# A change to a kernel

A Trainium2 kernel in Tile. Each change is traced through the code before it is run; then its result is given, and at the end why.

## The inputs

From the reference program:

~~~python
D_MODEL = 1024
BATCH = 1
SEQ = 512
DEPTH = 1
N_META = 16
D_FF = 2816
RET_HEADS = 4
RET_DK = 256
RET_DV = 512
RET_CHUNK = 128
ATT_HEADS = 8
ATT_DH = 128
IDX_HEADS = 8
IDX_DH = 64
TOPK_MAX = 256
DSA_QBLOCK = 32
ROPE_THETA = 10000.0
EPS = 1e-6
RET_QK = RET_HEADS * RET_DK
RET_V = RET_HEADS * RET_DV
ATT_W = ATT_HEADS * ATT_DH
IDX_Q = IDX_HEADS * IDX_DH
IN_SPLITS = (RET_QK, RET_QK, RET_V, RET_V, ATT_W, ATT_W, ATT_W, IDX_Q, IDX_DH, IDX_HEADS, D_MODEL, D_MODEL)
D_IN = sum(IN_SPLITS)
kernel_name = 'hybrid_retention_dsa_macaron'
_drawn_inputs = setup_inputs
def setup_inputs(seed: int = 0) -> dict:
    key = jax.random.key(seed)
    ks = jax.random.split(key, 16)
    f32 = jnp.float32
    def dense(k, fan_in, fan_out):
        return jax.random.normal(k, (DEPTH, fan_in, fan_out), f32) * fan_in ** -0.5
    def gain(k, shape):
        return 1.0 + 0.02 * jax.random.normal(k, shape, f32)
    return {
        'x': jax.random.normal(ks[0], (BATCH, SEQ, D_MODEL), f32),
        'meta_tokens': jax.random.normal(ks[1], (N_META, D_MODEL), f32),
        'ffn1_norm': gain(ks[2], (DEPTH, D_MODEL)),
        'ffn1_w_gate': dense(ks[3], D_MODEL, D_FF),
        'ffn1_w_up': dense(ks[4], D_MODEL, D_FF),
        'ffn1_w_down': dense(ks[5], D_FF, D_MODEL),
        'mix_norm': gain(ks[6], (DEPTH, D_MODEL)),
        'w_in': dense(ks[7], D_MODEL, D_IN),
        'w_ret_out': dense(ks[8], RET_V, D_MODEL),
        'w_att_out': dense(ks[9], ATT_W, D_MODEL),
        'w_mix_out': dense(ks[10], D_MODEL, D_MODEL),
        'ffn2_norm': gain(ks[11], (DEPTH, D_MODEL)),
        'ffn2_w_gate': dense(ks[12], D_MODEL, D_FF),
        'ffn2_w_up': dense(ks[13], D_MODEL, D_FF),
        'ffn2_w_down': dense(ks[14], D_FF, D_MODEL),
        'final_norm': gain(ks[15], (D_MODEL,)),
    }
def setup_inputs(seed=0):
    import zlib
    import numpy as np
    out = dict(_drawn_inputs(seed))
    spreads = {}
    factors = {'ffn1_norm': 5.001, 'mix_norm': 3.563, 'ffn2_norm': 7.467, 'final_norm': 2.86}
    for name, (base, spread) in spreads.items():
        noise = np.random.default_rng([zlib.crc32(name.encode()), seed]).standard_normal(out[name].shape)
        drawn = base * np.exp(spread * noise) if base else spread * noise
        out[name] = __import__('jax').numpy.asarray(drawn.astype(out[name].dtype))
    for name, factor in factors.items():
        out[name] = (out[name] * factor).astype(out[name].dtype)
    return out
~~~

## The kernel

This version passes the check below. Parts that the changes do not touch are left out, as marked.

~~~python
import math
from contextlib import ExitStack
import numpy as np
import concourse.bass as bass
import concourse.tile as tile
from concourse import mybir
from concourse.masks import make_identity
from concourse._compat import with_exitstack
F32 = mybir.dt.float32
F32R = mybir.dt.float32r
AF = mybir.ActivationFunctionType
ALU = mybir.AluOpType
PSUM = bass.MemoryType.PSUM
DRAM = bass.MemoryType.DRAM
P = 128
D = 1024
KD = D // P
S = 512
# ... lines 19 to 68 left out
def kernel_body(ctx: ExitStack, tc: tile.TileContext, x, meta, g1, wg1, wu1, wd1, gm,
# ... lines 70 to 77 left out
    def pool(name, bufs=1, space=None, side=None):
# ... lines 79 to 82 left out
    cpool = ctx.enter_context(tc.tile_pool(name="cpool", bufs=1))
# ... lines 84 to 92 left out
    mhalf = cpool.tile([P, 5], F32, name="mhalf")
    nc.gpsimd.memset(mhalf, -0.5)
# ... lines 95 to 184 left out
    def rstd_of(col, n, dim, dst, sp, psum, tail):
        nb = -(-n // P)
        ms = sp.tile([P, 5], F32, tag="ms", name="ms", bufs=2)
        nc.vector.tensor_scalar(ms[:, :nb], col[:, :nb], 1.0 / dim, EPS, ALU.mult, ALU.add)
        r = sp.tile([P, 5], F32, tag="rcol", name="rcol", bufs=2)
        nc.gpsimd.tensor_tensor(r[:, :nb], ms[:, :nb], mhalf[:, :nb], ALU.pow)
# ... lines 191 to 201 left out
        for c0 in range(0, n, S):
            cs = slice(c0, min(c0 + S, n))
            for i, part in enumerate((hi, lo)):
                nc.tensor.matmul(ps[:, cs], ones_r, part[:, cs], start=i == 0, stop=i == 1)
# ... lines 206 to 286 left out
    class Sevens:
# ... lines 288 to 293 left out
        def room(self, name):
# ... lines 295 to 334 left out
        def add_t(self, n, a, b):
            self.ts[n] = self.room(("g", "st")[n % 2 == 0])
# ... lines 337 to 407 left out
        def pair_steps(self, f, soon):
            d, th = {}, self.th
            def take_gate(i, ps, other):
                if i == 0:
                    d["g"], d["st"] = self.room("g"), self.room("st")
# ... lines 413 to 421 left out
            def take_up(i, ps, other):
                if i == 0:
                    d["u"] = self.room("g")
# ... lines 425 to 453 left out
    if True:
# ... lines 455 to 551 left out
        with tc.manual_schedule(engines={mybir.EngineType.PE, mybir.EngineType.Activation, mybir.EngineType.DVE}):
            pss = [pair_tile("psg"), pair_tile("psg")]
            keep_busy(10)
            nc.scalar.activation(junk[:, :4], mhalf[:, :4], AF.Square)
# ... lines 556 to 650 left out
        with tc.manual_schedule(engines=BUSY):
# ... lines 652 to 654 left out
            part = halves(psus[1])[0]
            mm3(part[:1], w1, xs, KD)
# ... lines 657 to 659 left out
            mm3(part[1:], w1, xs, KD)
# ... lines 661 to 880 left out
        def enter_mixer():
# ... lines 882 to 887 left out
            tp["make"] = lambda: room("tmp")[:, :T]
            dv["norm"] = rstd_steps(late["s"], T, D, late["R"], fp, lambda: mm_tile("psn"))
            dv["q"], dv["s"] = (place(t) for t in ("s2", "s1"))
        def room(name):
            return dv["pool"].tile([P, 1024], F32, tag="rm", name=name, bufs=4)
# ... lines 893 to 921 left out
        def add_ts(n, a, b):
            ts[n] = room("ts").rearrange("p (k t) -> p k t", k=4)
# ... lines 924 to 998 left out
        def rope_ops(at, cols):
            a, b = (p[0].bitcast(F32) for p in at)
            cs, sn = (t[:, cols] for t in tables)
            t1, t2 = (room("rope")[:, : cols.stop - cols.start] for _ in range(2))
# ... lines 1003 to 1019 left out
        class Values:
# ... lines 1021 to 1054 left out
            def last_tokens(self):
# ... lines 1056 to 1062 left out
                r = room("rest")[:, : 4 * P]
# ... lines 1064 to 1070 left out
            def steps(self, nxt, beside):
# ... lines 1072 to 1074 left out
                def step(i):
# ... lines 1076 to 1080 left out
                    def run(w, lower):
# ... lines 1082 to 1097 left out
                        if i in (1, 5, 7):
                            d[i] = room("part")
# ... lines 1100 to 1111 left out
                        if i == 13:
                            r = room("part")
# ... lines 1114 to 1121 left out
        def gate_step(c0, i):
# ... lines 1123 to 1125 left out
            def run(w, lower):
# ... lines 1127 to 1129 left out
                t = room("gate")[:, :S]
# ... lines 1131 to 1252 left out
    def place_tails(i):
        for r, part in ((0, 0), (32, 0), (64, 1)):
            nc.gpsimd.dma_start(tp["v"][r : r + NM].bitcast(F32).rearrange("q (c d) -> q c d", c=4),
                                vd[i, part].rearrange("(c q) d -> q c d", q=32)[:NM])
# ... lines 1257 to 1324 left out
    if True:
        TT = nc.vector.tensor_tensor
        heads = [dict(t=[], sg=[], o=[]) for _ in range(RH)]
# ... lines 1328 to 1434 left out
        def weighted(ps, vb, prob):
            for kb in range(4):
                vh, vl = (part[:, kb * P : (kb + 1) * P] for part in vb[:2])
# ... lines 1438 to 1441 left out
        def weigh(h, c):
# ... lines 1443 to 1451 left out
            TT(t, ps, d["sg"][c], ALU.mult)
# ... lines 1453 to 1457 left out
        def silu(h, ps):
            sg = rt.tile([P, S], F32, tag="sg", name="sg", bufs=4)
            nc.scalar.activation(sg, ps, AF.Silu)
            heads[h]["sg"].append(sg)
        def norm_sums(h):
# ... lines 1463 to 1466 left out
            ms = rt.tile([P, 5], F32, tag="ms", name="ms", bufs=2)
            nc.vector.tensor_scalar(ms[:, :4], col[:, :4], 1.0 / DV, EPS, ALU.mult, ALU.add)
            r = d["rcol"] = rt.tile([P, 5], F32, tag="rcol", name="rcol", bufs=2)
            nc.gpsimd.tensor_tensor(r[:, :4], ms[:, :4], mhalf[:, :4], ALU.pow)
# ... lines 1471 to 1477 left out
        def norm_all(h):
            d = heads[h]
            ps = sm_tile("psn")
            for i, part in enumerate(d["diag"]):
                nc.tensor.matmul(ps, ones_r, part, start=i == 0, stop=i == 1)
# ... lines 1483 to 1676 left out
        def keep_gate(ps):
            t = rt.tile([P, S], F32, tag="sg", name="gate", bufs=4)
# ... lines 1679 to 1807 left out
    def out_tile_goes_on(w, ps, k):
        mm3([(ps, slice(0, S))], [part[:, k:] for part in w], lambda _: ao_parts[k], 1, False, True, True)
# ... lines 1810 to 2023 left out
                    lower()
                    lower()
                    pending.insert(0, taken)
                fetch(h)
                if h == 1:
                    values_raw(5)
                if h == 2:
                    values_parts(5)
                if h == 4:
                    place_tails(5)
            def out_step(i, w, lower):
                if i == 2:
                    out_ = weigh_v(AH - 1)
                    for a in psats:
                        out_tile_goes_on(*a, KD - 2)
                    out_()()
                    for a in psats:
                        out_tile_goes_on(*a, KD - 1)
                    ps = sm_tile("psat")
                    mm3([(ps, slice(0, S))], w, lambda k: ao_parts[k], KD)
                    psats.append((w, ps))
                    return
                catch_up()
                ps = sm_tile("psat") if i else mm_tile("psat")[:, :S]
                mm3([(ps, slice(0, S))], w, lambda k: ao_parts[k], KD - 2, onto=True)
                psats.append((w, ps))
                if i == 0:
                    lower()
                    lower()
                for low in come_back(((0, 1), (2, 3))[i]):
                    low()
            at_step.update({"first": first_step, "query": query_step, "key": key_step, "gate": gate_step_,
                            "scored gate": scored_gate, "weighed gate": weighed_gate, "out": out_step})
            vs = []
            place_tails(4)
            with tc.manual_schedule(engines=BUSY):
                for _ in pipe:
                    pass
        mo_cols, mo_first = Cols(w_mo, 0, KD), []
        mgs = ExitStack()
        mgp = mgs.enter_context(pool("mgp", 1, side="right"))
        mg = []
        with pool("ou") as ou:
            tp.update(pool=ou, bufs=3)
            for c in range(2):
                t = ou.tile([P, S], F32, tag="gate", name="gate", bufs=1)
                nc.scalar.dma_start(t, gd[c])
                gate_acc(c, t)
            for c in range(KD):
                if c < len(psats):
                    ps = psats[c][1]
                else:
                    raw_pinned[:] = [True]
                    w = ao_cols.next()
                    ps = sm_tile("psat")
                    mm3([(ps, slice(0, S))], w, lambda k: ao_parts[k], KD)
                    if c == KD - 1:
                        mo_first += [mo_cols.next() for _ in range(2)]
                t = ou.tile([P, S], F32, tag="sa", name="sa", bufs=3)
                nc.scalar.dma_start(t, gd[KD + c])
                nc.vector.scalar_tensor_tensor(t, t, 1.0, ps, ALU.add, ALU.mult)
                if c in doubled:
                    nc.vector.tensor_tensor(t, t, acc_r[c], ALU.add)
                else:
                    nc.vector.scalar_tensor_tensor(t, t, 0.5, acc_r[c], ALU.mult, ALU.add)
                mh = mgp.tile([P, S], F32R, tag=f"mh{c}", name="mh")
                ml = mgp.tile([P, S], F32R, tag=f"ml{c}", name="ml")
                if c in doubled:
                    nc.scalar.activation(mh, t, AF.Copy, scale=0.5)
                    nc.vector.scalar_tensor_tensor(ml, t, 0.5, mh.bitcast(F32), ALU.mult, ALU.subtract)
                else:
                    split(t, mh, ml)
                mg.append((mh, ml))
    rtabs.close()
    f1s.close()
    units_on = ExitStack()
    f2w = units_on.enter_context(pool("f2w"))
    f2 = {}
    ssum3 = block_room("R")
    def pair_of(tag):
# ... lines 2104 to 2111 stand in the diff
        return lambda: pool_order(lo, src, accum_op=ALU.add)
    def parts(v, odd=False, how=in_two):
        if odd:
            hi, lo = (f2["odd"].tile([P, 2, S], F32R, tag=t, name=t, bufs=2) for t in ("dhi", "dlo"))
        else:
            hi, lo = (wpool.tile([P, 1024 + WPAD], F32R, tag=t, name=t, bufs=3)[:, :1024].rearrange("p (k c) -> p k c", k=2)
                      for t in ("whi", "wlo"))
        return hi, lo, how(v, hi, lo)
    def by_token(v):
        return v.rearrange("p (q x) -> p q x", x=32)
    class Unit:
        PRODUCTS = [("11", "B11", "X"), ("12", "B21", "Z"), ("s2", "T2", "X"), ("s1", "T1", "Y"),
                    ("21", "T3", "X"), ("12", "B22", "Y"), ("22", "T4", "X")]
        LOADS = {4: (("11", 0),), 5: (("21", 0),), 6: (("11", 2),), 7: (("22", 0), ("12", 0)), 8: (("21", 2),),
                 10: (("12", 2),), 11: (("22", 2),)}
        SUMS = {1: ((1, 2),), 2: ((3, 0),), 4: ((4, 0),), 5: ((3, 2),), 7: ((4, 2),)}
        FIRST_SUMS = {1: ((1, 2),), 3: ((3, 0),), 5: ((4, 0), (3, 2)), 7: ((4, 2),)}
        SPLITS = {0: ((2, 1), (4, 1)), 1: ((2, 0),), 2: ((1, 0), (1, 1)), 4: ((3, 0), (3, 1)), 7: ((4, 0),)}
        def __init__(self, u, prev):
            self.u, self.prev, self.q, self.d = u, prev, {}, {}
        def source(self, n, j):
            r0 = (int(n[1]) - 1) * 4 * P + j * P
            w = (wg2, wu2)[int(n[0]) - 1]
            return w[r0 : r0 + 2 * P, self.u * S : (self.u + 1) * S].rearrange("(k p) c -> p k c", p=P)
        def load(self, n, j, how=nc.sync.dma_start):
            if (n, j) not in self.q:
                self.q[n, j] = self.room(n, j)
            how(self.q[n, j], self.source(n, j))
        def room(self, n, j):
            if self.u in (1, 3) and (n, j) in (("12", 0), ("21", 0)):
                return f2["extra"][:, int(n[0]) - 1]
            return pair_of(f"w{n}{j}")
        def added_load(self, j):
            t = self.q["s1", j] = pair_of(f"s1{j}")
            in_order(t, self.source("21", j))
            pool_order(t, self.source("22", j), accum_op=ALU.add)
        def sums(self, n, j):
            q, TT = self.q, nc.vector.tensor_tensor
            if n == 0:
                q["s1", j] = pair_of(f"s1{j}")
                TT(q["s1", j], q["21", j], q["22", j], ALU.add)
            elif n == 1:
                q["s2", j] = pair_of(f"s2{j}")
                TT(q["s2", j], q["s1", j], q["11", j], ALU.subtract)
            elif n == 3:
                TT(q["21", j], q["11", j], q["21", j], ALU.subtract)
            else:
                TT(q["12", j], q["12", j], q["s2", j], ALU.subtract)
        def tokens(self, name, k, t):
            ts = slice(t * P, (t + 1) * P)
            if name[0] == "T":
                return [p[:, int(name[1]) - 1, k, ts] for p in f2["tt"]]
            k, t = k + 4 * (name[1] == "2"), t + 2 * (name[2] == "2")
            return [p[:, t * P : (t + 1) * P] for p in xs(k)]
        def is_far(self, i):
            return i % 2 == 0 and (self.u > 0 or i in (6, 8, 10))
        def ahead(self, i):
            if not self.is_far(i):
                return 3
            return 5 if self.u else 4
        def upper(self, i):
            v = self.q[self.PRODUCTS[i // 2][0], i % 2 * 2]
            return parts(v, i % 2 == 1 and (self.u > 0 or i > 1), (in_two, in_two_by_pool)[self.is_far(i)])
        def run(self, i, w, lower):
            d = self.d
            _, name, bank_ = self.PRODUCTS[i // 2]
            j, onto = i % 2 * 2, i // 2 in (2, 4, 5, 6)
            if i in (0, 2, 6):
                d[bank_] = mm2(f"psv{bank_}").rearrange("p (t c) -> p t c", t=2)
            for n, which in enumerate(((0, 1), (2,)) if self.is_far(i) else ((0, 1, 2),)):
                for t in range(2):
                    for k in range(2):
                        xh, xl = self.tokens(name, j + k, t)
                        for m in which:
                            a, b = ((xh, w[0]), (xl, w[0]), (xh, w[1]))[m]
                            nc.tensor.matmul(d[bank_][:, t], a, b[:, k, :], start=not onto and j + k + m == 0,
                                             stop=j + k == 3 and m == 2, skip_group_check=onto)
                    if n == 0 and t == 0:
                        lower()
            self.behind(i)
# ... lines 2192 to 2198 stand in the diff
                    TT(d[frm], d[bank_], d[frm], ALU.add)
                if i == at + 1 and at != 9:
                    self.silu(d[frm], 2 * (at == 11))
            if i == 13:
                self.scale(1, d[7], d[5])
            if p:
                p.finish(i)
            else:
                if i == 0:
                    token_sums(KD - 1)
# ... lines 2209 to 2215 stand in the diff
                                             AF.Copy)
                if i == 3:
                    norm_column()
                if i == 6:
                    self.load("22", 0)
                    self.load("22", 2)
            for n, j in (self.SUMS if p else self.FIRST_SUMS).get(i, ()):
                if p and n == 1:
                    self.sums(0, j)
                self.sums(n, j)
            nxt = self.next
            if nxt:
                for n, j in self.LOADS.get(i, ()):
                    nxt.load(n, j)
                if i in (11, 12):
                    nxt.sums(i - 11, 0)
            else:
                for g in {4: (0,), 6: (1,), 7: (2, 3)}.get(i, ()):
                    load_last(g)
        def silu(self, t, b0):
            for b in range(2):
                nc.scalar.activation(t[:, b], t[:, b], AF.Silu, scale=f2["r"][:, b0 + b : b0 + b + 1])
        def new_h(self):
            self.d["H"] = f2["room"].tile([P, 4, 512], F32, tag="H", name="H")
        def scale(self, half, up, sg):
            if "H" not in self.d:
                self.new_h()
            out = self.d["H"][:, 2 * half : 2 * half + 2, :].rearrange("p w (q b x) -> p (w q) b x", b=2, x=32)
            for b in range(2):
                r = f2["r"][:, 2 * half + b : 2 * half + b + 1]
# ... lines 2246 to 2252 stand in the diff
        def leave(self, n):
            z = self.d["z", n]
            for a in range(4):
                pool_order(hx[self.u, 2 * n : 2 * n + 2].rearrange("o k (m x) (a r) -> a x (o k m) r", x=32, a=4)[a],
                           z[32 * a : 32 * a + 32].rearrange("x o (q r) -> x (o q) r", r=64))
        def finish(self, i):
            H, sub = self.d.get("H"), lambda *a: nc.vector.tensor_tensor(*a, ALU.subtract)
            if i == 0:
                self.scale(0, self.d["X"], self.d[1])
            elif i == 6 and self.u:
                sub(H[:, 0::2], H[:, 2:4], H[:, 0::2])
            elif i == 7 and self.u:
                sub(H[:, 3], H[:, 3], H[:, 0])
                sub(H[:, 1], H[:, 1], H[:, 3])
            for n, (turned, left) in enumerate(((3, 4), (5, 6), (8, 10), (9, 12))[: 4 if self.u else 2]):
                if i == turned:
                    self.turn(n)
                if i == left:
                    self.leave(n)
    units = []
    for u in range(5):
        units.append(Unit(u, units[-1] if u else None))
    for a, b in zip(units, units[1:] + [None]):
        a.next = b
    glast = {}
    def load_last(g):
        t = glast[g] = pair_of(("w110", "w112", "s10", "s12")[g])
        for i, w in enumerate((wg2, wu2)):
            nc.sync.dma_start(t[:, :, i * 2 * P : (i + 1) * 2 * P],
                              w[2 * g * P : (2 * g + 2) * P, F1 * P :].rearrange("(k p) c -> p k c", p=P))
    def last_run(g, w, lower):
        if g == 0:
            glast["ps"] = [mm2("psl") for _ in range(2)]
        for b in range(4):
            ps = glast["ps"][b // 2][:, b % 2 * S : (b % 2 + 1) * S]
            for k in range(2):
                xh, xl = (t[:, b * P : (b + 1) * P] for t in xs(2 * g + k))
                for i, (x_, m) in enumerate(((xh, w[0]), (xl, w[0]), (xh, w[1]))):
                    nc.tensor.matmul(ps, x_, m[:, k, :], start=g + k + i == 0, stop=g == 3 and k == 1 and i == 2)
            if b == 0:
                lower()
# ... lines 2294 to 2300 stand in the diff
    def last_scale():
        H = glast["H"] = f2["room"].tile([P, 4, 512], F32, tag="H", name="H")
        for b in range(4):
            up = glast["ps"][b // 2][:, b % 2 * S + 2 * P : (b % 2 + 1) * S]
            half = b // 2
            out = H[:, half, :].rearrange("p (q b x) -> p q b x", b=2, x=32)[:, :, b % 2, :]
# ... lines 2307 to 2313 stand in the diff
        for a in range(4):
            nc.gpsimd.dma_start(hg.rearrange("o (m x) (a r) -> a x (o m) r", x=32, a=4)[a],
                                glast["z"][32 * a : 32 * a + 32].rearrange("x o (q r) -> x (o q) r", r=64))
    xq = {}
    def split_token_sum(n, i):
        t = xq[n in (2, 4), i]
        part = t[:, :, 2 * P :] if n in (2, 3) else t[:, :, : 2 * P]
        split(part, *(p[:, n - 1, 2 * i : 2 * i + 2, :] for p in f2["tt"]))
    def token_sums(c):
        TT, one, two = nc.vector.tensor_tensor, slice(0, 2 * P), slice(2 * P, S)
        i = c // 2 % 2
        a = xq[False, i]
        if c < 4:
            TT(a[:, :, one], a[:, :, two], a[:, :, one], ALU.subtract)
            return
        b = xq[True, i]
        TT(a[:, :, two], b[:, :, two], a[:, :, two], ALU.subtract)
        TT(b[:, :, two], b[:, :, two], a[:, :, one], ALU.subtract)
        TT(b[:, :, one], b[:, :, one], b[:, :, two], ALU.subtract)
    def norm_column():
        col = mm2("psn")
        for b in range(4):
# ... lines 2336 to 2343 stand in the diff
        steps_ += [(lambda g=g: parts(glast[g]), lambda *a, g=g: last_run(g, *a), 2 + (g < 3)) for g in range(4)]
        ws, begin = {}, {}
        for i, (upper, _, ahead_) in enumerate(steps_):
            begin.setdefault(i - ahead_, []).append(i)
        for i in range(3):
            ws[i] = steps_[i][0]()
            yield
            ws[i][2]()
            yield
        for i, (_, run, _) in enumerate(steps_):
            now = begin.get(i, ())
            for j in now:
                ws[j] = steps_[j][0]()
            run(ws.pop(i)[:2], lambda: [ws[j][2]() for j in now])
            yield
    unit_pipe = run_units()
    with pool("om") as ou:
        tp.update(pool=ou, bufs=3)
        def to_squares(c, hc):
            if c % 4 == 0:
# ... lines 2364 to 2369 stand in the diff
                                        squares[c // 4][32 * a : 32 * a + 32].rearrange("x m c y -> x m (c y)"))
        squares = []
        late_sums = block_sums(range(EARLY_SUMS, 8), lambda: [block_room(t) for t in ("R", "ssum2", "caus", "score3")],
                               nc.gpsimd.dma_start)
        cols = mo_cols
        EARLY = {2: (("11", 0), ("11", 2)), 3: (("s1", 0),), 4: (("12", 0), ("s1", 2)), 5: (("12", 2), ("21", 0)), 6: (("21", 2),)}
        one, two = slice(0, 2 * P), slice(2 * P, S)
        firsts, hcs = [pair_of(t) for t in ("s20", "s22")], []
        for j in (0, 2):
            units[0].q["11", j] = pair_of(f"w11{j}")
        def mixed(c):
            w = mo_first.pop(0)
            if c == 4:
                firsts.append(pair_of("s20"))
            for i in {0: range(4), 4: (4, 5), 5: (6, 7)}.get(c, ()):
                hcs.append(firsts[i // 2][:, i % 2] if i < 6 else ou.tile([P, S], F32, tag="hc", name="hc", bufs=2))
                in_order(hcs[i], hd[i])
            hc = hcs[c]
            ps = sm_tile("psmo")
            mm3([(ps, slice(0, S))], w, lambda k: mg[k], KD)
            if c < KD - 2:
                mo_first.append(cols.next())
            if c < 6:
                next(late_sums, None)
            for n, j in EARLY.get(c, ()):
                if n == "s1":
                    units[0].added_load(j)
                else:
                    units[0].load(n, j, in_order)
            if c >= 5:
                next(unit_pipe)
                next(unit_pipe)
            nc.vector.tensor_tensor(hc, ps, hc, ALU.add)
            h, l = new_x(c)
            if c % 2 == 0:
                xq[c > 3, c // 2 % 2] = pair_of(("w220", "w222", "w220", "s22")[c // 2])
            xc = xq[c > 3, c // 2 % 2][:, c % 2, :]
            for t in (one, two):
# ... lines 2408 to 2416 stand in the diff
                units[0].sums(1, 0)
        with tc.manual_schedule(engines=BUSY):
            for c in range(KD):
                mixed(c)
    raw_pinned.clear()
    raw_room.clear()
    mgs.close()
    accs.close()
    sel.close()
    mixps.close()
    with ExitStack() as later, ExitStack() as sides, ExitStack() as tts:
        mms = ExitStack()
# ... lines 2429 to 2434 stand in the diff
                                for name in ("z", "extra"))
        ttp2 = tts.enter_context(pool("tt2", 1, side="right"))
        f2["tt"] = [ttp2.tile([P, 4, 4, 2 * P], F32R, tag=f"t{c}", name=f"t{c}") for c in "hl"]
        hid, pb, hTok = {}, {}, []
        def bank2(name):
            return pb["pool"].tile([P, S], F32, tag="bank", name=name)
        def read_hidden(f):
            two, k = f % 4 // 2, f % 2
            src = hx[0, 2 * two : 2 * two + 2, k] if f < F0 else hg[2 * (f - F1) : 2 * (f - F1) + 2]
            hid[f, "raw"] = f2["hid"].tile([P, S], F32, tag="hraw", name="hraw", bufs=3)
            in_order(hid[f, "raw"].rearrange("p (h r) -> p h r", h=2), src.rearrange("h p r -> p h r"))
        def split_hidden(f):
            hid[f] = tuple(f2["hid"].tile([P, S], F32R, tag=f"h{c}{f}", name=f"h{c}") for c in "hl")
            return in_two(hid[f, "raw"], *hid[f])
        tokens = {}
        def read_tokens(i):
            t = tokens[i] = block_room(("R", "R", "ssum2")[i % 3])
            in_order(t, ht[i // 4, i % 4 * P : (i % 4 + 1) * P].rearrange("t a q -> t (a q)"))
        def take_tokens(i):
            cs = slice(i // 4 * S, (i // 4 + 1) * S)
            nc.scalar.activation(hTok[i % 4][:, cs].rearrange("p (c a y) -> p c a y", c=4, a=4),
                                 tokens[i].rearrange("p (a c y) -> p c a y", a=4, c=4), AF.Copy)
        def add_sums(b, cs, ps):
            nc.vector.scalar_tensor_tensor(hTok[b][:, cs], ps, 0.5, hTok[b][:, cs], ALU.mult, ALU.add)
        def products(ps, b, k, w, j, first, last, onto=False):
            h, l = hid[k]
            bs = slice(b * P, (b + 1) * P)
            for i, (a, m) in enumerate(((h, w[0]), (h, w[1]), (l, w[0]))):
                nc.tensor.matmul(ps, a[:, bs], m[:, j, :], start=first and i == 0, stop=last and i == 2,
                                 skip_group_check=onto)
        def down(f0, nf, n, taken_by):
            d = {}
            steps = []
            for at in range(n):
                c, k0 = divmod(at * 2, nf)
                def pre(at=at, c=c, k0=k0):
                    if at % 2 == 0:
                        d["raw"] = wpool.tile([P, 2048], F32, tag="raw", name="raw", bufs=2).rearrange("p (k c) -> p k c", k=4)
                    d[at] = d["raw"][:, at % 2 * 2 : at % 2 * 2 + 2]
                    rows = slice((f0 + k0) * P, (f0 + k0 + 2) * P)
                    in_order(d[at], wd2[rows, c * S : (c + 1) * S].rearrange("(k p) c -> p k c", p=P))
                def run(w, lower, c=c, k0=k0):
                    if k0 == 0 and "pool" in pb:
                        d["ps"] = [bank2("psd") for _ in range(4)]
                    elif k0 == 0:
                        d["ps"] = [t[:, i * S : (i + 1) * S] for t in [mm2("psd") for _ in range(2)] for i in range(2)]
                    for b in range(4):
                        for k in range(k0, k0 + 2):
                            products(d["ps"][b], b, f0 + k, w, k - k0, k == 0, k == nf - 1)
                        if b == 1:
                            lower()
                            if todo:
                                todo.pop(0)()
                    if k0 == nf - 2:
                        for b in range(4):
                            add_sums(b, slice(c * S, (c + 1) * S), d["ps"][b])
                            taken_by(b, c)
                steps.append((pre, lambda at=at: d[at], run))
            return steps, d
        todo = []
        def keep(b, c):
            pass
        fin = {}
        def square_sum(b, i, cs):
            junk = fin["p"].tile([P, 512], F32, tag="junk", name="junk", bufs=2)
            nc.scalar.activation(junk[:, : cs.stop - cs.start], hTok[b][:, cs], AF.Square,
                                 accum_out=fin["sums"][:, b, i : i + 1])
        def mean(b, i, last):
            at = fin["sums"][:, b, i : i + 1]
            nc.vector.tensor_scalar(at, at, 1.0 / D, fin["sums"][:, b, i - 1 : i] if i else EPS, ALU.mult, ALU.add)
            if last:
                r = fin["p"].tile([P, 1], F32, tag="fr", name="fr", bufs=4)
                nc.gpsimd.tensor_tensor(r, at, mhalf[:, 0:1], ALU.pow)
                return r
        def mean_square(b, i, cs):
            h, at = hTok[b][:, cs], fin["sums"]
            junk = fin["p"].tile([P, 512], F32, tag="junk", name="junk", bufs=2)
            nc.vector.tensor_tensor_reduce(junk[:, : cs.stop - cs.start], h, h, 1.0 / D, at[:, b, i - 1 : i],
                                           ALU.mult, ALU.add, at[:, b, i : i + 1])
        def root(b, i):
            r = fin["p"].tile([P, 1], F32, tag="fr", name="fr", bufs=4)
            nc.gpsimd.tensor_tensor(r, fin["sums"][:, b, i : i + 1], mhalf[:, 0:1], ALU.pow)
# ... lines 2517 to 2610 left out
        held = []
        steps += last[:2] + [(*t[:2], lambda w, lower: held.append(w)) for t in last[2:]]
        pipe = steps_through([t[:3] for t in steps], ahead)
        with tc.manual_schedule(engines=BUSY):
# ... lines 2615 to 2618 left out
            f2["hid"] = hids2.enter_context(pool("hid2", 1, side="right"))
# ... lines 2620 to 2641 left out
            fp = fin["p"] = later.enter_context(pool("f2", 1))
# ... lines 2643 to 2683 left out
            for part, cs in zip(parts, quarters):
                for d, w in ends:
                    half_product(part, d, w, 1, w is held[0], w is held[1], False, cs)
# ... lines 2687 to 2690 left out
            for i, (part, at) in enumerate(zip(parts, ats)):
                add_sums(1, at, part)
# ... lines 2693 to 2728 left out
~~~

## The check

Each version is built for the chip and then run in the instruction-level simulator with its race detector on. The run must end, and the outputs must be finite and agree with the reference within bounds. A version can fail by a data race, a semaphore race, a deadlock, NaN or inf, wrong values, a read of memory that it has not written, or a refusal by the build. The simulator fills memory that was never written with NaN and refuses most reads of bytes that still belong to an earlier tile. Tile gives a tile its slot at its first write; tiles of one tag take their slots in the order in which the code first writes them, while other ready work may be reordered; a deadlock over slots is found when the kernel is built.

## Change 1, to the kernel above

~~~diff
--- before.py
+++ after.py
@@ -2104,8 +2104,8 @@
         return f2w.tile([P, 2, S], F32, tag=tag, name=tag, bufs=1 + (tag == "w220"))
     def mm2(name):
         return f2["mm"].tile([P, 1024], F32, tag="mm", name=name)
-    def room2(name):
-        return f2["room"].tile([P, 2, S], F32, tag="rm", name=name, bufs=3)
+    def room2(i, name):
+        return f2["room"].tile([P, 2, S], F32, tag=f"rm{i}", name=name)
     def in_two_by_pool(src, hi, lo):
         nc.scalar.activation(hi, src, AF.Copy)
         nc.scalar.activation(lo, src, AF.Copy, scale=-1.0)
@@ -2192,7 +2192,7 @@
         def behind(self, i):
             d, p, TT = self.d, self.prev, nc.vector.tensor_tensor
             if i in (1, 5, 7):
-                d[i] = room2("part")
+                d[i] = room2(i // 2 % 3, "part")
                 nc.scalar.activation(d[i], d[{1: "X", 5: "X", 7: "Y"}[i]], AF.Copy)
             for at, frm, bank_ in ((3, 1, "Z"), (9, 7, "X"), (11, 5, "Y")):
                 if i == at:
@@ -2209,7 +2209,7 @@
                 for n, at in self.SPLITS.get(i, ()):
                     split_token_sum(n, at)
                 if i == 1:
-                    f2["ss"] = room2("ss")[:, :, : 2 * P]
+                    f2["ss"] = room2(1, "ss")[:, :, : 2 * P]
                     for t in range(2):
                         nc.scalar.activation(f2["ss"][:, t].rearrange("p (b a y) -> p a b y", b=2, a=4),
                                              ssum3[:, t * 2 * P : (t + 1) * 2 * P].rearrange("p (a b y) -> p a b y", b=2, a=4),
@@ -2246,7 +2246,7 @@
                 nc.vector.scalar_tensor_tensor(out[:, :, b, :], by_token(up[:, b]), r, by_token(sg[:, b]),
                                                ALU.mult, ALU.mult)
         def turn(self, n):
-            z = self.d["z", n] = f2["z"][:, n % 2] if self.u < 4 else room2("z")
+            z = self.d["z", n] = f2["z"][:, n % 2] if self.u < 4 else room2((2, 0, 1, 2)[n], "z")
             for u in range(2):
                 v = n % 2 * 2 + u
                 nc.vector.transpose(z[:, u], self.d["H"][:, v % 2 * 2 + v // 2])
@@ -2294,7 +2294,7 @@
         for n in ((0, 3, 4, 5), (6, 7), (8, 9), (10, 12))[g]:
             units[4].finish(n)
     def last_silu():
-        glast["sg"] = room2("sg").rearrange("p a c -> p (a c)").rearrange("p (b c) -> p b c", b=4)
+        glast["sg"] = room2(0, "sg").rearrange("p a c -> p (a c)").rearrange("p (b c) -> p b c", b=4)
         for b in range(4):
             nc.scalar.activation(glast["sg"][:, b], glast["ps"][b // 2][:, b % 2 * S : b % 2 * S + 2 * P], AF.Silu,
                                  scale=f2["r"][:, b : b + 1])
@@ -2307,7 +2307,7 @@
             nc.vector.scalar_tensor_tensor(out, by_token(up), f2["r"][:, b : b + 1], by_token(glast["sg"][:, b]),
                                            ALU.mult, ALU.mult)
     def last_turn():
-        z = glast["z"] = room2("zl").rearrange("p a c -> p (a c)").rearrange("p (o c) -> p o c", o=4)
+        z = glast["z"] = room2(1, "zl").rearrange("p a c -> p (a c)").rearrange("p (o c) -> p o c", o=4)
         for u in range(4):
             nc.vector.transpose(z[:, u], glast["H"][:, u % 2, u // 2 * 2 * P : (u // 2 + 1) * 2 * P])
     def last_leave():
@@ -2336,8 +2336,7 @@
             nc.tensor.matmul(col[:, b : b + 1], f2["ss"][:, b // 2, b % 2 * P : (b % 2 + 1) * P], ones, start=True, stop=True)
         ms = f2w.tile([P, 4], F32, tag="ms", name="ms")
         nc.vector.tensor_scalar(ms, col[:, :4], 1.0 / D, EPS, ALU.mult, ALU.add)
-        r = f2["r"] = f2["room"].tile([P, 4], F32, tag="r", name="r")
-        nc.gpsimd.tensor_tensor(r, ms, mhalf[:, :4], ALU.pow)
+        nc.gpsimd.tensor_tensor(f2["r"], ms, mhalf[:, :4], ALU.pow)
     def run_units():
         steps_ = [(lambda un=un, i=i: un.upper(i), lambda *a, un=un, i=i: un.run(i, *a), un.ahead(i))
                   for un in units for i in range(14)]
@@ -2364,6 +2363,7 @@
                 own = acc_pool[0].tile([P, 4, S], F32, tag=f"accr{c // 4}", name="squares")
                 squares.append(own.rearrange("p k t -> p (k t)").rearrange("p (m c y) -> p m c y", m=16, c=4))
             nc.vector.transpose(squares[c // 4][:, :, c % 4, :], hc)
+        def squares_go(c):
             if c % 4 == 3:
                 for a in range(4):
                     nc.gpsimd.dma_start(ht[c // 4].rearrange("(m x) a q -> a x m q", x=32)[a],
@@ -2408,9 +2408,10 @@
                 nc.scalar.activation(xc[:, t].rearrange("p (b a y) -> p a b y", b=2, a=4),
                                      hc[:, t].rearrange("p (a b y) -> p a b y", b=2, a=4), AF.Identity,
                                      scale=gains[:, 2, c : c + 1])
+            to_squares(c, hc)
             split(xc, h[:, :S], l[:, :S])
             add_square(hc, ssum3, c == 0, ou, S)
-            to_squares(c, hc)
+            squares_go(c)
             if c in (1, 3, 5):
                 token_sums(c)
             if c == 6:
@@ -2429,6 +2430,8 @@
         f2["mm"] = mms.enter_context(pool("f2mm", 4, PSUM))
         mm_done = mms.close
         f2["room"] = sides.enter_context(pool("f2r", 1, side="right"))
+        f2["r"] = f2["room"].tile([P, 4], F32, tag="r", name="r")
+        room2(2, "part")
         units[0].new_h()
         f2["odd"] = tts.enter_context(pool("f2d", 1, side="right"))
         f2["z"], f2["extra"] = (wpool.tile([P, 2048], F32, tag="raw", name=name, bufs=2).rearrange("p (a k c) -> p a k c", a=2, k=2)
~~~

### Trace

1. The hunks in order.
- `room2(i, name)`: one tag `rm` with `bufs=3` becomes tags `rm0`, `rm1`, `rm2`. The call has no `bufs`, so each takes the pool's 1 (`pool("f2r", 1, side="right")`).
- `behind`: `d[i] = room2(i // 2 % 3, "part")` for i in 1, 5, 7.
- `f2["ss"]`: moves to `rm1`.
- `turn`: for unit 4, z takes tags 2, 0, 1, 2 for n = 0 to 3.
- `last_silu`: `rm0`. `last_turn`: `rm1`.
- `norm_column`: no longer creates `r`; the pow on gpsimd writes `f2["r"]` directly.
- `to_squares`: split in two. The DMAs to `ht` become `squares_go`.
- `mixed`: `to_squares(c, hc)` moves ahead of `split` and `add_square`; `squares_go(c)` stands where the whole used to be.
- The block after `f2["room"]` opens: `f2["r"]` is created, and `room2(2, "part")` is called with its result unused.

2. Space in `f2r`. Before: three slots of 2*512*4 = 4096 bytes a partition, plus `r` and `H`. After: three tags of one such slot each, plus `r` and `H`. The growth is nil, so no sum is needed.

3. The tags in `behind`. Precedence is left to right: i = 1 gives 0 % 3 = 0; i = 5 gives 2 % 3 = 2; i = 7 gives 3 % 3 = 0. So `d[1]` and `d[7]` of one unit both take `rm0`, which has one slot, `d[5]` takes `rm2`, and `rm1` is not used by any part. Question: is `d[1]` finished before `d[7]` is first written?

4. Life of `d[1]` in unit 0.
- i = 1: `nc.scalar.activation(d[i], d["X"], AF.Copy)` writes it.
- i = 3: `TT(d[frm], d[bank_], d[frm], ALU.add)` with (3, 1, "Z") updates it.
- i = 4: `at + 1` with at = 3, so `self.silu(d[1], 0)` rewrites it in place as the gate.
- After that, the only printed reader is `self.scale(0, self.d["X"], self.d[1])` in `finish` at i == 0. `finish` is called as `p.finish(i)` from the next unit's `behind`, so it belongs to unit 1, i = 0.

Inside `scale` the last operand is `sg`, read by `scalar_tensor_tensor(out..., by_token(up[:, b]), r, by_token(sg[:, b]), ...)`. Thus `d[1]` lives from i = 1 of unit 0 past i = 13.

5. First write of `d[7]`: at i = 7 of unit 0, `nc.scalar.activation(d[7], d["Y"], AF.Copy)`. It needs the slot of `rm0`, which the live `d[1]` holds. The release needs the `scale(0, ...)` of unit 1, i = 0.

In the earlier version three slots served here: `d[1]`, `ss`, `d[5]` are allocated first, and `ss` is read last by the matmuls of `norm_column` at i = 3, so `d[7]` finds that slot free.

6. Question: can `scale(0, ...)` run before the write of `d[7]`, by reordering? Its `up` is `self.d["X"]`. The bank X is taken once, at i = 0 (`if i in (0, 2, 6)`: X, Z, Y). Products 2, 4 and 6, at i = 4/5, 8/9 and 12/13, add onto it (`onto` for 2, 4, 5, 6). So `scale` waits for the matmuls of i = 13.

Those of i = 12 write X after the reader at i = 9: (9, 7, "X") gives `TT(d[7], d["X"], d[7], ALU.add)`. That TT reads `d[7]`, hence waits for the write at i = 7.

The chain is: write of `d[7]` → TT at i = 9 → matmuls of i = 12 and 13 into X → `scale(0, ...)` → release of `d[1]` → slot for the write of `d[7]`. It is closed by data dependences alone, whatever engines `BUSY` (its definition is left out) holds in order. The cycle stands in unit 0 and repeats in all five units.

7. Question: could the spare `room2(2, "part")` supply a slot? It has tag `rm2`, is never written, and takes a slot only at a first write. It does not help `rm0`.

8. `d[5]` on `rm2`: written at i = 5, TT at i = 11 with Y, silu at i = 12, read by `self.scale(1, d[7], d[5])` at i = 13. The next user of `rm2` is unit 1's `d[5]`. This one closes.

9. `ss` on `rm1`: written at i = 1 for unit 0 and read at i = 3; the next user is unit 4's z for n = 2. Closed.

10. z of unit 4: n = 0 (`finish(3)`) on `rm2`, after `d[5]` is used at i = 13. n = 1 (`finish(5)`) on `rm0`, after `scale(0, ...)` in `finish(0)`. n = 2 on `rm1`, where nothing is live. n = 3 (`finish(9)`) on `rm2`, after n = 0 leaves at `finish(4)`. Their order is sound, but the earlier cycle precedes them. `last_silu` on `rm0` and `last_turn` on `rm1` follow z1 and z2; their callers in the tail are partly unprinted, and the verdict does not rest on them.

11. `f2["r"]`: created right after the pool opens. `norm_column` at i = 3 writes it by gpsimd pow from `ms` and `mhalf`, all in SBUF, which GpSimd may touch. The first reader is `silu` at i = 4. The write precedes it under that name, so no unwritten read.

12. Squares: at c % 4 == 0 `to_squares` creates the tile before the transpose writes it. `hc` is complete after `tensor_tensor(hc, ps, hc, ALU.add)`, which stands above. `squares_go(3)` and `squares_go(7)` issue the DMAs after the fourth transpose in code, and Tile supplies the semaphore. `add_square` is not printed, but its argument `hc` was read after it by the earlier transpose as the value, so moving the transpose ahead is no hazard in view. Closed.

13. Weighing. No build refusal over space or operands appears in the printed lines. The single finding is the cycle over the one slot of `rm0`, met first in unit 0 at i = 7 and certain on every schedule, since the dependences through bank X close it. No stale read is possible, because the write never gets its slot. The forecast is a deadlock over slots, found when the kernel is built.

Verdict before the run: it deadlocks (chance of passing: 3 in 100).

### Result

The version deadlocked.

~~~text
DeadlockException: Deadlock detected!
Tile w122_12293 (needed by I-12294, InstDMACopy from kernel.py::2139) is waiting for a slot of tag 'w122' (without tag= or offset=, a tile's tag is its name) of pool 'f2w' (bufs=1); all of that tag's slots are held by w122_11907.
Tile w110_12459 (needed by I-12460, InstDMACopy from kernel.py::2139) is waiting for a slot of tag 'w110' (without tag= or offset=, a tile's tag is its name) of pool 'f2w' (bufs=1); all of that tag's slots are held by w110_12170.
Tile part_12229 (needed by I-12230, InstActivation from kernel.py::2196) is waiting for a slot of tag 'rm0' of pool 'f2r' (bufs=1); all of that tag's slots are held by part_12086.
Tile w220_12234 (needed by I-12235, InstDMACopy from kernel.py::2139) is waiting for a slot of tag 'w220' (without tag= or offset=, a tile's tag is its name) of pool 'f2w' (bufs=2); all of that tag's slots are held by w220_11863, w220_12211.
Tile w222_12313 (needed by I-12314, InstDMACopy from kernel.py::2139) is waiting for a slot of tag 'w222' (without tag= or offset=, a tile's tag is its name) of pool 'f2w' (bufs=1); all of that tag's slots are held by w222_12213.
Tile w112_12506 (needed by I-12507, InstDMACopy from kernel.py::2139) is waiting for a slot of tag 'w112' (without tag= or offset=, a tile's tag is its name) of pool 'f2w' (bufs=1); all of that tag's slots are held by w112_12215.
Tile w212_12548 (needed by I-12549, InstDMACopy from kernel.py::2139) is waiting for a slot of tag 'w212' (without tag= or offset=, a tile's tag is its name) of pool 'f2w' (bufs=1); all of that tag's slots are held by w212_12253.
Tile w210_13080 (needed by I-13081, InstDMACopy from kernel.py::2139) is waiting for a slot of tag 'w210' (without tag= or offset=, a tile's tag is its name) of pool 'f2w' (bufs=1); all of that tag's slots are held by w210_12483.
[cut]
~~~

## Trying a fix

Steps 3 to 6 found it: part_12229, needed by I-12230 at line 2196, is `d[7]`; part_12086, holding `rm0`, is `d[1]`. The set-off is `room2(i // 2 % 3, "part")`. The repair must give `d[7]` its own slot; `rm1` is free after `ss`.

~~~diff
--- before.py
+++ after.py
@@ -2193,5 +2193,5 @@
             d, p, TT = self.d, self.prev, nc.vector.tensor_tensor
             if i in (1, 5, 7):
-                d[i] = room2(i // 2 % 3, "part")
+                d[i] = room2({1: 0, 5: 2, 7: 1}[i], "part")
                 nc.scalar.activation(d[i], d[{1: "X", 5: "X", 7: "Y"}[i]], AF.Copy)
             for at, frm, bank_ in ((3, 1, "Z"), (9, 7, "X"), (11, 5, "Y")):
~~~

The three parts that are live together now hold three tags. `ss` leaves `rm1` at i = 3, before `d[7]` at i = 7, and `d[7]` is last read at i = 13, before unit 4's z for n = 2. No tag or byte is added. What remains is the left-out order of the tail, where `last_turn` needs `rm1` after that z has left, and faults hidden behind the cut message. Chance of passing: 88 in 100.

The patched version passed the check.

The pass confirms that this build no longer deadlocks and that its outputs agree with the reference; the patched version was not run on a chip. The patch cures the fault: `d[1]`, `d[5]` and `d[7]` each hold a slot while they are live together. It gives up no part of the change. The other hunks passed only together with it, so no run proves any of them alone.

## Why change 1 failed

Tile gives a tile its slot at its first write, so a tag with one slot must not serve a second tile whose first write the last reader of the first tile depends on. The dependences come from the code, and the slot rule is Tile's. Before the change `rm` had `bufs=3` for all parts, and `d[7]` could take the slot that `ss` left after i = 3.

On a chip. The build stops while the instructions are being ordered, so no program exists and nothing reaches a chip.

The trace in hindsight. Steps 3 to 6 decided it, and they hold: the tag numbers 0, 2, 0, the life of `d[1]` up to `scale`, and the chain through bank X. Step 10 leaves the callers of `last_silu` and `last_turn` open, and step 12 rests on the unprinted `add_square`; the pass of the patched version settles both for the check.

To carry over. When a shared tag with several slots is split into tags of one slot each, evaluate the index for every use and follow each tile to its last reader. If that reader depends on the next tile of the same tag being written, the build deadlocks.
